# A change to a kernel

A Trainium2 kernel in raw Bass. Each change is traced through the code before it is run; then its result is given, and at the end why.

## The inputs

From the reference program:

~~~python
D_MODEL = 1024
BATCH = 1
SEQ = 1024
DEPTH = 2
N_META = 16
A_HEADS = 8
HEAD_DIM = 64
A_WIDTH = A_HEADS * HEAD_DIM
KV_RANK = 256
IDX_HEADS = 4
IDX_DIM = 64
TOPK_MAX = 256
Q_BLOCK = 128
ROPE_THETA = 500000.0
ROT_DIM = HEAD_DIM // 4
B_HEADS = 8
B_HEAD_DIM = 64
B_WIDTH = B_HEADS * B_HEAD_DIM
DECAY_LORA = 64
AAA_LORA = 64
MV_LORA = 32
GATE_LORA = 160
GN_EPS = 64e-5
FFN_HIDDEN = 4 * D_MODEL
NORM_EPS = 1e-6
A_COLS = A_WIDTH + KV_RANK + IDX_HEADS * IDX_DIM + IDX_DIM + IDX_HEADS
B_COLS = 3 * B_WIDTH + DECAY_LORA + AAA_LORA + GATE_LORA
IN_COLS = A_COLS + B_COLS
kernel_name = "hymba_dsa_rwkv7_hybrid_trunk"
~~~

The reference program's inputs, by name, type and shape:

~~~text
x: float32 [1, 1024, 1024]
meta_tokens: float32 [16, 1024]
norm_mix_pre: float32 [2, 1024]
norm_mix_post: float32 [2, 1024]
norm_ffn_pre: float32 [2, 1024]
norm_ffn_post: float32 [2, 1024]
w_in: float32 [2, 1024, 2916]
mu_shift: float32 [2, 1824]
kv_norm: float32 [2, 256]
w_uk: float32 [2, 256, 64]
w_uv: float32 [2, 256, 64]
idx_k_norm_g: float32 [2, 64]
idx_k_norm_b: float32 [2, 64]
time_w0: float32 [2, 512]
time_w2: float32 [2, 64, 512]
time_a0: float32 [2, 512]
time_a2: float32 [2, 64, 512]
time_g2: float32 [2, 160, 512]
time_k_k: float32 [2, 512]
time_k_a: float32 [2, 512]
time_r_k: float32 [2, 512]
ln_x_w: float32 [2, 512]
ln_x_b: float32 [2, 512]
w_in_vmix: float32 [1, 1024, 32]
mu_vmix: float32 [1, 32]
time_v0: float32 [1, 512]
time_v2: float32 [1, 32, 512]
w_o: float32 [2, 1024, 1024]
w_up: float32 [2, 1024, 4096]
w_down: float32 [2, 4096, 1024]
~~~

## The kernel

This version passes the check below. Parts that the changes do not touch are left out, as marked.

~~~python
from contextlib import ExitStack, contextmanager
import numpy as np
import concourse.bass as bass
from concourse import mybir
F32 = mybir.dt.float32
I32 = mybir.dt.int32
U8 = mybir.dt.uint8
ALU = mybir.AluOpType
ACT = mybir.ActivationFunctionType
P = 128
D = 1024
KT = D // P
SEQ, META = 1024, 16
T = SEQ + META
DEPTH = 2
SLICES, SW = 3, 348
W = SLICES * SW
CH = 64
NCH = -(-T // CH)
ZW = NCH * CH
HEAD = 64
TOPK = 256
KV = 256
FFN = 4 * D
MT_FFN = FFN // P
QB = 128
NQB = -(-T // QB)
FIRST_SEL = TOPK // QB
NSEL = NQB - FIRST_SEL
RING = 4
# ... lines 31 to 36 left out
NZ = 24
# ... lines 38 to 40 left out
UNITS = NZ + KT + MT_FFN + KT * (FFN // D)
# ... lines 42 to 54 left out
ACOL, NA_ = {}, 0
# ... lines 56 to 58 left out
ITEMS = ("u0", "u1", "center", "u2", "kivar", "rot_qi0", "u3", "rot_qi1", "rot_ki", "u4", "u5", "u6", "csq", "u7", "u8",
         "key", "val", "u9", "rot_q0", "rot_q1", "u10", "rot_q2", "rot_q3", "u11", "rot_key",
         *(f"u{n}" for n in range(12, NZ)))
TRI = {name: n % 2 for n, name in enumerate(ITEMS)}
TRI_USES = [sum(t == side for t in TRI.values()) for side in range(2)]
TRI_USE = {name: sum(TRI[m] == TRI[name] for m in ITEMS[:n]) for n, name in enumerate(ITEMS)}
VIRTUAL = [name for name in ITEMS if name[0] != "u"]
ARENA = KT * W + MT_FFN * W
U0, Z0 = 0, KT * W
SC0 = Z0 + NZ * ZW
# ... lines 69 to 75 stand in the diff
X_A0 = Z0 + Z_QI * ZW
X_KK0 = SC0
X_VF0 = X_S0 + 4 * ZW
X_ROWS0 = X_KK0 + 4 * ZW
X_HEADS0 = X_ROWS0 + W
HEADS = 8
HSUM, HSPREAD = 4 * HEADS, 4 * P
# ... lines 83 to 89 stand in the diff
PT0 = SM0 + 4 * W
PTW = 2 * (NQB - 1) * P
assert PT0 + 2 * PTW <= Z0 and NQB * P <= PTW
ATT0 = TAIL0 + 2 * P
QX0 = ATT0 + 4 * P
assert QX0 + P <= TAIL0 + 1048
def chunk_buffers():
# ... lines 97 to 102 left out
    at = {}
    for name, n in sizes.items():
        space = next(s for s in spaces if s[0] + n <= s[1])
        at[name] = space[0]
        space[0] += n
    return at
CB = chunk_buffers()
# ... lines 110 to 155 left out
class Tally:
    def __init__(self, eng, sems, **credit):
        self.eng, self.sems, self.n, self.i, self.per = eng, sems, dict(credit), None, {}
    def value(self, name, more=0):
        n = self.n[name] + more
        return self.i * self.per.get(name, 0) + n if self.i is not None and self.per.get(name, 0) else n
    def next(self, name, more=1):
        self.n[name] = self.n.get(name, 0) + more
        return self.value(name)
# ... lines 165 to 167 left out
    def loop(self, times, **per):
        start = dict(self.n)
        with self.eng.Fori(0, times) as i:
            self.i, self.per = i, per
            for name in per:
                self.n.setdefault(name, 0)
            yield i
            self.i, self.per = None, {}
        for name, n in self.n.items():
            was = start.get(name, 0)
            assert n - was == per.get(name, 0), (name, n - was, per.get(name, 0))
            self.n[name] = was + times * (n - was)
def trunk(nc, h_in, units, small, params, consts, rope, heads, out):
    with ExitStack() as ctx:
        def sb(name, cols, dt=F32):
            return ctx.enter_context(nc.sbuf_tensor(name, [P, cols], dt))
        arena = sb("arena", ARENA)
        ring = sb("ring", RING * D)
# ... lines 186 to 190 left out
        stat = little[:, 7 * NSEL + 4 * NQB:7 * NSEL + 4 * NQB + 20]
        omka = little[:, 7 * NSEL + 4 * NQB + 20:7 * NSEL + 4 * NQB + 24]
        ps = ctx.enter_context(nc.psum_tensor("ps", [P, 8, 512], F32))
        h_dram = nc.dram_tensor("h_scratch", (KT, P, W), F32, kind="Internal").ap()
        att_dram = nc.dram_tensor("att_scratch", (P, 4, W), F32, kind="Internal").ap()
        v_dram = nc.dram_tensor("vfirst_scratch", (4, P, T), F32, kind="Internal").ap()
        names = (
            "dve_done", "act_done",
            "consts_in", "small_in", "h_loaded", "h_stored", "v_stored", "v_in", "att_stored", "att_in",
# ... lines 200 to 206 stand in the diff
            "attn_in", "score_ready", "sm_ready", "prob_ready",
            "pt_ready", "pt_out", "pv_ready", "inv_ready", "att_out", "mask_ready", "mask_spread", "attn_done",
            "lora_in", "lora_ready", "lora_out", "kk_in", "kk_sq", "kk_sums", "kk_max", "kk_inv", "kk_ready", "kk_out", "heads_in",
# ... lines 210 to 212 left out
        S = {n: ctx.enter_context(nc.semaphore(n)) for n in names}
        landed = [ctx.enter_context(nc.semaphore(f"unit_landed{k}")) for k in range(RING)]
        h_landed = [ctx.enter_context(nc.semaphore(f"h_landed{k}")) for k in range(KT)]
        block = ctx.enter_context(nc.Block())
        def tile(base, k=0, n=W, stride=W):
            return arena[:, base + k * stride:base + k * stride + n]
        def four(base, n, stride=ZW):
# ... lines 220 to 228 left out
        def par(l, name, j=0, n=1):
            c = l * NP_ + PCOL[name] + j
            return prm[:, c:c + n]
        def ax(name, a=0, n=None):
            return aux[:, ACOL[name] + a:ACOL[name] + a + (n or AUX[name] - a)]
        def cb(name, n):
            at = CB[name]
            return arena[:, at:at + n] if at < ARENA else ax("cos", at - ARENA, n)
# ... lines 237 to 239 left out
            return ps[:, b, c0:c0 + 4 * n].rearrange("p (g n) -> p g n", g=4)
        def over4(ap):
            return ap.unsqueeze(1).broadcast_to([P, 4, ap.shape[1]])
        ident = const("ident")
        eps_norm, eps_gn = const("eps")[:, 0:1], const("eps")[:, 1:2]
        stage = arena[:, TAIL0:TAIL0 + W]
        rstd = arena[:, TAIL0:TAIL0 + W]
        junk = [arena[:, TAIL0 + 1048 + 264 * j:TAIL0 + 1048 + 264 * (j + 1)].bitcast(U8) for j in range(3)]
        omm = arena[:, TAIL0 + 1840:TAIL0 + 1840 + NZ]
# ... lines 249 to 261 stand in the diff
        pt = lambda u, r: arena[:, PT0 + (u % 2) * PTW + r * (NQB - 1) * P:PT0 + (u % 2) * PTW + PTW]\
            .rearrange("p (b q) -> p b q", q=P)
        rinv = z(Z_KI, 4 * P)
        att_t = arena[:, ATT0:ATT0 + 4 * P].rearrange("p (g q) -> p g q", g=4)
        flat = ps[:, :, :].rearrange("p b n -> p (b n)")
        relu = [arena[:, Z0 + Z_V * ZW + 512 * j:Z0 + Z_V * ZW + 512 * (j + 1)] for j in range(4)]
# ... lines 268 to 276 left out
        def rows(b):
            return min(QB, T - b * QB)
# ... lines 279 to 293 left out
        NLOG = len(logits)
# ... lines 295 to 297 left out
        packed = NQB - 1
        jobs = [(b, g) for b in range(packed) for g in range(4)] + [(packed, 0)]
        SCORES = 2 * (len(jobs) - 1) + 1
        members = lambda b: range(1 if b == packed else 2)
        ends = lambda u: 0 <= u < len(jobs) and (u + 1 == len(jobs) or jobs[u + 1][0] > jobs[u][0])
# ... lines 303 to 305 left out
        turn_at, spread_at, NTURN = {}, {}, 0
        for u in range(len(jobs) + 2):
# ... lines 308 to 310 left out
            if ends(u - 2):
                spread_at[jobs[u - 2][0]] = NTURN
                NTURN += 1
        turn_end = {u: turn_at[u] + len(members(b)) * len(turns(b)) for u, (b, g) in enumerate(jobs)}
        def score_col(u, r):
            if jobs[u][0] < 4:
                return 512 * (2 * (u % 2) + r)
            return 1024 * r
        def score_before(u):
# ... lines 320 to 332 stand in the diff
            def dma(o, i, name):
                nc.gpsimd.dma_start(o, i).then_inc(S[name], 16)
            dma(cst[:, :], consts, "consts_in")
            dma(prm[:, :], params, "consts_in")
# ... lines 337 to 347 stand in the diff
                    dst = z(ORDER[n])[:, 1:W]
                    pool.wait_ge(S["stage_in"], w.next("stage_in"))
                    nc.gpsimd.tensor_tensor(dst, dst, stage[:, 0:W - 1], ALU.add).then_inc(S["z_ready"], 1)
                    w.next("z_ready")
                def rope_on_pool(name, x, j):
                    tmp = rope_tmp[j % 2]
                    pool.wait_ge(S["turned"], w.next("turned"))
                    nc.gpsimd.tensor_tensor(tmp, tmp, ax("sin"), ALU.mult).then_inc(S["pool_done"], 1)
                    w.next("pool_done")
                    nc.gpsimd.tensor_tensor(x, x, ax("cos"), ALU.mult).then_inc(S["pool_done"], 1)
# ... lines 358 to 363 stand in the diff
                rope_on_pool("rot_q1", z(Z_Q + 1), 1)
                add_shifted(10)
                rope_on_pool("rot_q2", z(Z_Q + 2), 2)
# ... lines 367 to 369 left out
                for n in range(12, NZ):
                    add_shifted(n)
                pool.wait_ge(S["z_ready"], w.value("z_ready"))
# ... lines 373 to 375 left out
                for b in range(NQB):
# ... lines 377 to 383 left out
                    pool.wait_ge(S["att_out"], w.next("att_out"))
# ... lines 385 to 387 left out
                pool.wait_ge(S["att_stored"], w.next("att_stored", 16 * NQB))
# ... lines 389 to 392 left out
                dma(head_room, heads, "heads_in")
                dma(four(X_A0, T), att_dram[:, :, 0:T], "att_in")
                if l == 0:
                    pool.wait_ge(S["v_stored"], w.next("v_stored", 64))
                pool.wait_ge(S["mix_ready"], w.next("mix_ready", 5))
                for k in range(KT):
                    dma(h_at(k), h_dram[k] if l else h_in[k], "h_loaded")
# ... lines 400 to 409 stand in the diff
            pool.wait_ge(S["out_stored"], w.next("out_stored", 16 * KT))
        @block.tensor
        def _(pe):
            w = Tally(pe, S)
            mm = nc.tensor.matmul
            def project(count, rhs, first, group=1, ready=None):
                tiles_in = max(2, RING // group)
                visits = tiles_in * group // RING
                with w.loop(count // tiles_in, tile_out=tiles_in) as i:
                    for j in range(tiles_in):
                        pe.wait_ge(S["tile_out"], w.next("tile_out"))
                        b = SLICES * (j % 2)
                        for g in range(group):
                            u = j * group + g
                            pe.wait_ge(landed[u % RING], i * (16 * visits) + 16 * ((first + u) // RING + 1))
                            for k in range(KT):
                                if ready:
                                    pe.wait_ge(S[ready[0]], ready[1] + ready[2][k])
                                for s in range(SLICES):
                                    ins = mm(ps[:, b + s, 0:SW],
                                             ring[:, (u % RING) * D + k * P:(u % RING) * D + (k + 1) * P],
                                             rhs(g * KT + k)[:, slice_(s)],
                                             start=(g == 0 and k == 0), stop=(g == group - 1 and k == KT - 1))
                            ins.then_inc(S["unit_done"], 1)
# ... lines 434 to 445 left out
            def unit(l, n, extra=()):
                name, first = f"u{n}", l * UNITS + n
# ... lines 448 to 452 left out
                for k in range(KT):
# ... lines 454 to 458 left out
                    if k == KT - 1:
                        ins.then_inc(S["unit_done"], 1)
                    for j in extra[2 * k:2 * k + 2]:
                        logit(l, j)
            def logit(l, j):
                b, k0, kn, h = logits[j]
                r, n, at = HEAD * (h % 2), rows(b), l * NLOG + j
                if at >= 2:
                    pe.wait_ge(S["relu_ready"], at - 1)
                mm(ps[0:n, 6 + j % 2, 0:kn], z(Z_QI + h // 2)[r:r + HEAD, b * QB:b * QB + n],
                   z(Z_KI)[r:r + HEAD, k0:k0 + kn], start=True, stop=True).then_inc(S["logit_ready"], 1)
            def turn(l, name, lhs, src):
# ... lines 471 to 473 left out
                for s in range(SLICES):
                    ins = mm(ps[:, b + s, 0:SW], lhs, src[:, slice_(s)], start=True, stop=True)
# ... lines 476 to 481 stand in the diff
                kr = cb4("kr%d" % odd, P)
                kap, rt = kr[:, :, 0:CH], kr[:, :, CH:P]
# ... lines 484 to 487 left out
                def heads(out, lhs, rhs, start=True, stop=True):
# ... lines 489 to 551 left out
            for l in range(DEPTH):
                base = l * UNITS
# ... lines 554 to 621 left out
                for u in range(len(jobs) + 2):
                    if u < len(jobs):
                        b, g = jobs[u]
                        if score_before(u) > 0:
                            pe.wait_ge(S["sm_ready"], l * SCORES + score_before(u))
                        for k0 in range(0, SEL_W[b], 512):
                            kn = min(512, SEL_W[b] - k0)
                            for r in members(b):
                                c = score_col(u, r) + k0
                                if b == packed:
                                    ins = mm(flat[:, c:c + kn], qx, key[:, k0:k0 + kn], start=True, stop=True)
                                else:
                                    h = slice(HEAD * r, HEAD * (r + 1))
                                    ins = mm(flat[:, c:c + kn], z(Z_Q + g)[h, b * QB:(b + 1) * QB],
# ... lines 636 to 641 stand in the diff
                        for r in members(b):
                            pe.wait_ge(S["prob_ready"], w.next("prob_ready"))
                            for k0, kc in turns(b):
                                pe.wait_ge(S["pt_out"], l * NTURN + turned + 1)
                                for kb in range(k0, k0 + kc):
                                    kn = rows(kb)
# ... lines 648 to 652 left out
                    if ends(u - 2):
# ... lines 654 to 656 left out
                        pe.wait_ge(S["pt_out"], l * NTURN + turned + 1)
                        sums = stat[:, 8 * (b % 2):8 * (b % 2) + 8]
                        for g in range(1 if b == packed else 4):
                            for r in range(2):
                                col = 0 if b == packed else 2 * g + r
# ... lines 662 to 679 stand in the diff
                def lora(a, x):
                    nonlocal njob
                    pe.wait_ge(S["lora_out"], w.next("lora_out"))
                    b = SLICES * (njob % 2)
                    for s in range(SLICES):
                        ins = mm(ps[:, b + s, 0:SW], a, x[:, slice_(s)], start=True, stop=True)
# ... lines 686 to 689 left out
                pe.wait_ge(S["lora_out"], w.value("lora_out", 2))
# ... lines 691 to 708 left out
                used = 12 * l
# ... lines 710 to 735 left out
                for g in range(4):
                    if g == 0:
                        pe.wait_ge(S["post_used"], used + 7)
# ... lines 739 to 748 left out
                    pe.wait_ge(S["post_used"], used + 8 + g)
                    for s in range(SLICES):
                        ins = mm(ps[:, s, 0:SW], head_spread(g), head_rows[:, slice_(s)], start=True, stop=True)
                    ins.then_inc(S["spread_ready"], 1)
                pe.wait_ge(S["gate_out"], w.next("gate_out"))
                pe.wait_ge(S["post_used"], used + 12)
                pe.wait_ge(S["att_in"], 16 * (l + 1))
                project(KT, lambda k: tile(X_A0, k, W, ZW) if k < 4 else yv(k - 4), base + NZ,
# ... lines 757 to 765 stand in the diff
            w = Tally(act, S)
            go = nc.scalar.activation
            nc.scalar.sem_inc(S["tile_out"], 2)
            nc.scalar.sem_inc(S["pt_out"], 2)
            nc.scalar.sem_inc(S["lora_out"], 2)
            nc.scalar.sem_inc(S["y_out"], 1)
            for name, n in (("tile_out", 2), ("pt_out", 2), ("lora_out", 2)):
                w.skip(name, n)
            def root(n, b=0):
                act.wait_ge(S["sq_used"], w.value("sq_used", 2))
                go(thirds(rstd), banks(b), ACT.Sqrt, bias=eps_norm, scale=1.0 / n).then_inc(S["root_ready"], 1)
            def squares(count, src, sq, n, b=0, ready=False, landed=False):
                for k in range(count):
                    if landed:
                        act.wait_ge(h_landed[k], 16)
                    if ready:
                        act.wait_ge(S["h_ready"], w.next("h_ready"))
                    act.wait_ge(S["sq_used"], w.next("sq_used"))
                    go(sq[k % 2], src(k), ACT.Square).then_inc(S["sq_ready"], 1)
                root(n, b)
            def copies(count, dst, func=ACT.Copy, group=1):
                with w.loop(count // 2, unit_done=2 * group, tile_out=2) as i:
                    for j in range(2):
                        act.wait_ge(S["unit_done"], w.next("unit_done", group))
                        go(thirds(dst(i * 2 + j)), banks(SLICES * j), func).then_inc(S["tile_out"], 1)
# ... lines 791 to 801 stand in the diff
                    act.wait_ge(S["z_ready"], used)
                go(thirds(stage), banks(tri_bank(name)), ACT.Copy, scale=par(l, "mu", j)).then_inc(tri(name), 1)
                act.wait_ge(tri(name), tri_out(l, name))
                act.sem_inc(S["stage_in"], 1)
            def relus(l, js):
                for j in js:
                    b, k0, kn, h = logits[j]
                    at = l * NLOG + j
                    act.wait_ge(S["logit_ready"], at + 1)
                    if at >= 4:
                        act.wait_ge(S["relu_used"], at - 3)
                    go(relu[j % 4][0:rows(b), 0:kn], ps[0:rows(b), 6 + j % 2, 0:kn], ACT.Relu).then_inc(S["relu_ready"], 1)
            def turned_out(l, name, j):
# ... lines 815 to 817 left out
                go(thirds(rope_tmp[j % 2]), banks(tri_bank(name)), ACT.Copy).then_inc(tri(name), 1)
                act.wait_ge(tri(name), tri_out(l, name))
                act.sem_inc(S["turned"], 1)
# ... lines 821 to 845 left out
            for l in range(DEPTH):
# ... lines 847 to 881 left out
                act.wait_ge(S["virt_done"], virt_at(l, "val"))
                go(thirds(key), banks(tri_bank("key")), ACT.Copy).then_inc(tri("key"), 1)
                c = tri_bank("val")
                go(val[:, 0:8, :], ps[:, c, :].rearrange("p (b d) -> p b d", d=HEAD), ACT.Copy)
                go(val[0:rows(8), 8, :], ps[0:rows(8), c + 1, 0:HEAD], ACT.Copy).then_inc(tri("val"), 1)
# ... lines 887 to 896 left out
                act.wait_ge(S["c_ready"], l + 1)
                for n in range(12, NZ):
                    shifted(l, n)
# ... lines 900 to 913 stand in the diff
                            for k0, kc in turns(b):
                                act.wait_ge(S["pt_ready"], w.next("pt_ready"))
                                kn = rows(k0 + kc - 1)
                                go(pt(u - 1, r)[0:kn, k0:k0 + kc, :],
                                   ps[0:kn, 4 + turned % 2, 0:kc * P].rearrange("p (k q) -> p k q", q=P),
                                   ACT.Copy).then_inc(S["pt_out"], 1)
                                turned += 1
                    if ends(u - 2):
                        n = P if jobs[u - 2][0] == packed else 4 * P
                        act.wait_ge(S["pt_ready"], w.next("pt_ready"))
                        if jobs[u - 2][0]:
# ... lines 925 to 930 stand in the diff
                    go(yv(g), tile(X_KK0, g, W, ZW), ACT.Square).then_inc(S["kk_sq"], 1)
                act.wait_ge(S["attn_done"], w.next("attn_done"))
                go(z(Z_LORA)[0:64], z(Z_LORA)[0:64], ACT.Tanh).then_inc(S["act_done"], 1)
                act.wait_ge(S["act_done"], w.next("act_done"))
                go(z(Z_XG), z(Z_XG), ACT.Sigmoid).then_inc(S["act_done"], 1)
                act.wait_ge(S["act_done"], w.next("act_done"))
                go(z(Z_MISC)[0:32], z(Z_MISC)[0:32], ACT.Sigmoid).then_inc(S["act_done"], 1)
                act.wait_ge(S["act_done"], w.next("act_done"))
                act.sem_inc(S["lora_in"], 1)
                outs = [(dst, name, g) for dst, name in ((X_S0, "w0"), (X_A0, "a0"), (X_Y0, "v0"))[:3 if l else 2]
                        for g in range(4)]
                for j, (dst, name, g) in enumerate(outs):
                    if j == 4:
                        act.wait_ge(S["kk_max"], w.next("kk_max"))
                        go(head_rows, head_rows, ACT.Sqrt).then_inc(S["root_ready"], 1)
                    act.wait_ge(S["lora_ready"], w.next("lora_ready"))
                    go(thirds(tile(dst, g, W, ZW)), banks(SLICES * (j % 2)), ACT.Sigmoid,
                       bias=par(l, name, g), scale=1.0).then_inc(S["lora_out"], 1)
# ... lines 949 to 956 left out
                for g in range(4):
                    act.wait_ge(S["post_used"], 12 * l + g + 1)
                    go(tile(X_KK0, g, W, ZW), yv(g), ACT.Square).then_inc(S["gn_sq"], 1)
                act.wait_ge(S["var_ready"], w.next("var_ready"))
                go(thirds(head_rows), ps[0:HEADS, 0:SLICES, 0:SW], ACT.Sqrt, bias=eps_gn[0:HEADS], scale=1.0 / HEAD)\
                    .then_inc(S["root_ready"], 1)
                for g in range(4):
                    act.wait_ge(S["gate_ready"], w.next("gate_ready"))
                    go(thirds(tile(X_KK0, g, W, ZW)), banks(SLICES), ACT.Copy).then_inc(S["gate_out"], 1)
                copies(KT, lambda k: arena[:, bass.ds(k * W + MIX0, W)])
# ... lines 967 to 978 stand in the diff
        def _(dve):
            v = nc.vector
            for name, n in (("sq_used", 2), ("kk_out", 2), ("s_out", 2)):
                nc.vector.sem_inc(S[name], n)
            w = Tally(dve, S, tile_out=2, s_out=2, y_out=1, kk_out=2)
            def do(ins):
                ins.then_inc(S["dve_done"], 1)
                dve.wait_ge(S["dve_done"], w.next("dve_done"))
            def normed(l, gain):
                dve.wait_ge(S["root_ready"], w.next("root_ready"))
                do(v.reciprocal(rstd, rstd))
                for k in range(KT):
                    v.scalar_tensor_tensor(tile(U0, k), h_at(k), par(l, gain, k), rstd, ALU.mult, ALU.mult)\
                        .then_inc(S["u_ready"], 1)
                w.skip("u_ready", KT)
                dve.wait_ge(S["u_ready"], w.value("u_ready"))
            def sum_squares(src):
                for k in range(KT):
                    dve.wait_ge(S["tile_out"], w.next("tile_out"))
                    do(v.tensor_tensor(sq_one if k else sq_sum, src(k), src(k), ALU.mult))
                    if k:
                        do(v.tensor_tensor(sq_sum, sq_sum, sq_one, ALU.add))
                dve.sem_inc(S["sq_ready"], 1)
            def add_normed(l, src, gain, res):
                dve.wait_ge(S["root_ready"], w.next("root_ready"))
                do(v.reciprocal(rstd, rstd))
                scaled = []
                for k in range(KT + 1):
                    if k < KT:
                        v.scalar_tensor_tensor(src(k), src(k), par(l, gain, k), rstd, ALU.mult, ALU.mult)\
                            .then_inc(S["dve_done"], 1)
                        scaled.append(w.next("dve_done"))
                    if k == 0:
                        dve.wait_ge(S["h_loaded"], res_loaded)
                    else:
                        dve.wait_ge(S["dve_done"], scaled[k - 1])
                        v.tensor_tensor(h_at(k - 1), res(k - 1), src(k - 1), ALU.add).then_inc(S["h_ready"], 1)
                w.skip("h_ready", KT)
                dve.wait_ge(S["h_ready"], w.value("h_ready"))
            def rope(l, name, x, tmp):
                dve.wait_ge(S["virt_done"], virt_at(l, name))
                v.tensor_tensor(thirds(tmp), banks(tri_bank(name)), thirds(ax("sin")), ALU.mult).then_inc(tri(name), 1)
# ... lines 1021 to 1026 stand in the diff
                done = []
                for j, b in enumerate(blocks):
                    n, c = rows(b), slice(b - FIRST_SEL, b - FIRST_SEL + 1)
                    if j >= len(junk):
                        dve.wait_ge(S["dve_done"], done[j - len(junk)])
                    v.tensor_scalar(junk[j % 3][0:n, 0:SEL_W[b]], sc(b)[0:n], trial[0:n, c], None,
                                    ALU.is_ge, ALU.add, accum_out=count[0:n, c]).then_inc(S["dve_done"], 1)
                    done.append(w.next("dve_done"))
                dve.wait_ge(S["dve_done"], done[-1])
# ... lines 1036 to 1083 left out
            def dve_operands(w, i, odd):
                at = bass.ds(i * CH, CH)
# ... lines 1086 to 1147 left out
            for l in range(DEPTH):
# ... lines 1149 to 1205 left out
                for u in range(len(jobs) + 3):
                    if u < len(jobs):
# ... lines 1208 to 1212 left out
                        for r in members(b):
                            at = 16 + 2 * (u % 2) + r
# ... lines 1215 to 1219 left out
                        first, blocks, per_job = {0: (0, [2, 3], 1), 1: (0, [2, 3], 1), 2: (2, [4, 5], 2),
# ... lines 1221 to 1236 left out
                    if ends(u - 1):
                        b = jobs[u - 1][0]
                        sums = stat[:, 8 * (b % 2):8 * (b % 2) + (1 if b == packed else 8)]
# ... lines 1240 to 1257 left out
                        dve.sem_inc(S["att_out"], 1)
# ... lines 1259 to 1297 left out
                v.tensor_tensor(k4, k4, y4, ALU.mult).then_inc(S["dve_done"], 1)
# ... lines 1299 to 1330 left out
                for g in range(4):
# ... lines 1332 to 1334 left out
                    if g == 0:
                        dve.wait_ge(S["root_ready"], w.next("root_ready"))
# ... lines 1337 to 1339 left out
                dve.sem_inc(S["gn_inv"], 1)
# ... lines 1341 to 1343 left out
                dve.sem_inc(S["mix_ready"], 1)
                for g in range(4):
                    y = yv(g)
                    dve.wait_ge(S["spread_ready"], w.next("spread_ready"))
                    v.scalar_tensor_tensor(thirds(y), thirds(y), par(l, "lnw", g), banks(0), ALU.mult, ALU.mult)\
                        .then_inc(S["post_used"], 1)
                    dve.wait_ge(S["post_used"], w.next("post_used"))
                    do(v.scalar_tensor_tensor(y, y, par(l, "lnb", g), bonus(g), ALU.add, ALU.add))
                    dve.wait_ge(S["gate_out"], w.next("gate_out"))
                    v.tensor_tensor(y, y, gate(g), ALU.mult).then_inc(S["mix_ready"], 1)
# ... lines 1354 to 1366 stand in the diff
    import numpy as _np
    import concourse.bacc as _bacc
    from concourse import mybir as _mybir
# ... lines 1370 to 1372 left out
    h = _np.concatenate([f["meta_tokens"], f["x"][0], zeros(W - T, D)], axis=0).T.reshape(KT, P, W)
# ... lines 1374 to 1384 left out
    units = _np.concatenate([blocks(w) for l in range(DEPTH)
                             for w in (columns(l), f["w_o"][l], f["w_up"][l], f["w_down"][l])], axis=0)
    def small(l):
# ... lines 1388 to 1419 left out
~~~

## The check

Each version is built for the chip and then run in the instruction-level simulator with its race detector on. The run must end, and the outputs must be finite and agree with the reference within bounds. A version can fail by a data race, a semaphore race, a deadlock, NaN or inf, wrong values, a read of memory that it has not written, or a refusal by the build. The simulator fills memory that was never written with NaN and refuses most reads of bytes that still belong to an earlier tile. The race detector takes semaphore waits and drains, with what follows from them, as order. Queue order serves between TensorE's matmuls and transposes, except in the row-tile case below; on another engine it does not order a compute instruction's write after an earlier compute instruction's read, whatever the distance. It also counts as data races, when nothing orders them, two engines on one PSUM bank and 32-partition quadrant, reads included; two matmuls from different row tiles of one tiling mode into one bank and quadrant; and two Pool instructions in which different Q7 cores both read or both write the same 16 partitions, the cores being counted from each operand's start partition. A wait on an engine's compute instruction covers its earlier compute instructions. Most reads of SBUF or PSUM bytes last written under another tensor's name are refused, padding included.

## Change 1, to the kernel above

~~~diff
--- before.py
+++ after.py
@@ -69,7 +69,16 @@
 SEL_W = [min(P * (b + 1), T) for b in range(NQB)]
 SC_AT = [sum(SEL_W[FIRST_SEL:b]) for b in range(NQB)]
 TAIL0 = SC0 + sum(SEL_W[FIRST_SEL:])
-HID0 = KT * W
+SPLIT, HALF = W // 2, W // 4
+SQUARES = FFN // D
+PRODUCTS = 7
+PAIRS = 2 * SQUARES * KT // 2
+TU0 = KT * W
+HID0 = TU0 + 6 * W
+WS0 = HID0 + KT * W
+TH0 = WS0 + 4 * W
+OUT0 = TH0 + 6 * W
+assert OUT0 + KT * W <= ARENA and 8 * 4 * P <= 4 * W
 assert TAIL0 + 1840 + NZ <= ARENA
 X_S0 = U0
 X_Y0 = Z0 + Z_Q * ZW
@@ -83,7 +92,8 @@
 assert X_VF0 + 3 * T <= Z0 and X_HEADS0 + HSUM + HSPREAD <= ARENA
 MIX0 = Z0 + Z_R * ZW
 H0 = MIX0 + KT * W
-SQ0 = H0 + KT * W
+SQ0 = Z0
+assert WS0 + 4 * W <= H0
 KEY0 = Z0 + Z_C * ZW
 VAL0 = Z0 + (Z_C + 1) * ZW
 SM0 = U0
@@ -200,7 +210,8 @@
             "out_stored",
             "unit_done",
             "tile_out", "z_ready",
-            "sq_ready", "sq_used", "root_ready", "u_ready", "h_ready", "mix_ready", "hid_ready",
+            "sq_ready", "sq_used", "root_ready", "u_ready", "h_ready", "mix_ready",
+            "products", "acc_free", "first_out", "sums_ready", "weights_ready",
             "tri0", "tri1", "virt_done", "stage_in", "omm_ready", "ki_sq", "ki_root", "ki_normed", "csq_ready", "c_root",
             "c_ready", "turned", "roped", "pool_done", "var_ready", "wi_ready",
             "idx_in", "logit_ready", "relu_ready", "relu_used",
@@ -249,13 +260,30 @@
         mask01 = arena[:, TAIL0:TAIL0 + 2 * P]
         h_at = lambda k: tile(H0, k)
         mix_at = lambda k: tile(MIX0, k)
-        f_at = lambda k: tile(U0, k)
+        f_at = lambda k: tile(OUT0, k)
         sq_at = [tile(SQ0, j) for j in range(2)]
         zsq = [z(22), z(23)]
         ki_sq, ki_rstd, c_rstd = z(20), z(21), z(20)
         rope_tmp = [z(16), z(17)]
         sq_sum, sq_one = ax("cos", 0, W), ax("cos", W, W)
-        res_at = lambda k: tile(HID0, k)
+        res_at = lambda k: tile(U0, k)
+        acc_at = lambda n: ps[:, 2 * (n % 4):2 * (n % 4) + 2, 0:HALF]
+        first_of, u_sum = ax("w2a2", 0, SPLIT), ax("w2a2", SPLIT, SPLIT)
+        def side_of(base, k, side):
+            return arena[:, base + k * W + side * SPLIT:base + k * W + (side + 1) * SPLIT]
+        def parts(base, k0, k1, side):
+            return arena[:, base + k0 * W:base + k1 * W].rearrange("p (k n) -> p k n", n=W)[:, :, side * SPLIT:(side + 1) * SPLIT]
+        def t_at(base, i, k0, k1):
+            at = base + (0, 1, None, 2)[i - 1] * 4 * SPLIT
+            return arena[:, at + k0 * SPLIT:at + k1 * SPLIT].rearrange("p (k n) -> p k n", n=SPLIT)
+        def w_sum(p, i):
+            at = WS0 + (p % 2) * 4 * 4 * P + (i - 1) * 4 * P
+            return arena[:, at:at + 4 * P]
+        def pair_slots(q, j):
+            pos = NZ + KT + 2 * j + q * KT
+            return pos, pos % RING, pos % RING + 1
+        halves = lambda ap: ap.rearrange("p (s n) -> p s n", s=2)
+        sums_of = lambda l, q: 6 * ((SQUARES + 1) * l + q)
         key = tile(KEY0)
         val = arena[:, VAL0:VAL0 + NQB * HEAD].rearrange("p (b d) -> p b d", d=HEAD)
         sm = [[tile(SM0, 2 * j + r) for r in range(2)] for j in range(2)]
@@ -320,13 +348,22 @@
             return 2 * (u - 1) if jobs[u][0] < 4 else 2 * u
         @block.sync
         def _(sp):
-            for k in range(RING):
-                sp.dma_start(ring[:, k * D:(k + 1) * D], units[k]).then_inc(landed[k], 16)
-            with sp.Fori(1, DEPTH * UNITS // RING) as i:
-                for k in range(RING):
-                    sp.wait_ge(S["unit_done"], i * RING + (k + 1 - RING))
-                    sp.dma_start(ring[:, k * D:(k + 1) * D],
-                                 units[bass.ds(i * RING + k, 1)].rearrange("a p n -> (a p) n")).then_inc(landed[k], 16)
+            def source(at):
+                l, pos = divmod(at, UNITS)
+                if pos < NZ + KT:
+                    return at
+                q, i = divmod(pos - NZ - KT, 2 * KT)
+                first = l * UNITS + NZ + KT
+                return first + KT * q + i if i < KT else first + MT_FFN + SQUARES * (i - KT) + q
+            for at in range(DEPTH * UNITS):
+                k = at % RING
+                if at >= RING:
+                    l, pos = divmod(at - RING, UNITS)
+                    if pos < NZ + KT:
+                        sp.wait_ge(S["unit_done"], l * (NZ + KT) + pos + 1)
+                    else:
+                        sp.wait_ge(S["products"], PRODUCTS * (l * PAIRS + (pos - NZ - KT) // 2 + 1))
+                sp.dma_start(ring[:, k * D:(k + 1) * D], units[source(at)]).then_inc(landed[k], 16)
         @block.gpsimd
         def _(pool):
             w = Tally(pool, S)
@@ -337,11 +374,15 @@
             for k in range(KT):
                 nc.gpsimd.dma_start(h_at(k), h_in[k]).then_inc(h_landed[k], 16)
             for l in range(DEPTH):
-                dma(ax("w2a2", 0, NA_ - 2 * W), small[l], "small_in")
                 if l:
                     for k in range(KT):
                         pool.wait_ge(S["h_ready"], w.next("h_ready"))
+                        if k == 0:
+                            dma(ax("w2a2", 0, NA_ - 2 * W), small[l], "small_in")
                         dma(h_dram[k], h_at(k), "h_stored")
+                else:
+                    dma(ax("w2a2", 0, NA_ - 2 * W), small[l], "small_in")
+                if l:
                     pool.wait_ge(S["h_stored"], w.next("h_stored", 16 * KT))
                 dma(ax("cos", 0, 2 * W), rope, "small_in")
                 def add_shifted(n):
@@ -358,6 +399,20 @@
                     pool.wait_ge(S["pool_done"], w.next("pool_done"))
                     nc.gpsimd.tensor_tensor(x, x, tmp, ALU.add).then_inc(S["roped"], 1)
                     w.next("roped")
+                def weight_sums(l, q, j):
+                    p = l * PAIRS + q * KT // 2 + j
+                    pos, a, b = pair_slots(q, j)
+                    quarter = lambda k, right: ring[:, k * D + right * 4 * P:k * D + (right + 1) * 4 * P]
+                    for k in (a, b):
+                        pool.wait_ge(landed[k], 16 * ((l * UNITS + pos) // RING + 1))
+                    if p >= 2:
+                        pool.wait_ge(S["products"], PRODUCTS * (p - 1))
+                    for i, x, y, op in ((1, quarter(b, 0), quarter(b, 1), ALU.add),
+                                        (2, w_sum(p, 1), quarter(a, 0), ALU.subtract),
+                                        (3, quarter(a, 0), quarter(b, 0), ALU.subtract),
+                                        (4, quarter(a, 1), w_sum(p, 2), ALU.subtract)):
+                        nc.gpsimd.tensor_tensor(w_sum(p, i), x, y, op).then_inc(S["weights_ready"], 1)
+                        pool.wait_ge(S["weights_ready"], w.next("weights_ready"))
                 pool.wait_ge(S["small_in"], 32 * (l + 1))
                 add_shifted(3)
                 rope_on_pool("rot_q0", z(Z_Q), 0)
@@ -400,10 +455,14 @@
                 for k in range(KT):
                     pool.wait_ge(S["h_ready"], w.next("h_ready"))
                     dma(h_dram[k], h_at(k), "h_stored")
-                pool.wait_ge(S["h_stored"], w.next("h_stored", 16 * KT))
-                pool.wait_ge(S["unit_done"], (l + 1) * UNITS - (FFN // D - 1))
-                for k in range(KT):
-                    dma(res_at(k), h_dram[k], "h_loaded")
+                for q in range(2 * SQUARES):
+                    for j in range(KT // 2):
+                        weight_sums(l, q, j)
+                    if q == 2 * SQUARES - 2:
+                        pool.wait_ge(S["h_stored"], w.next("h_stored", 16 * KT))
+                        pool.wait_ge(S["products"], PRODUCTS * (l * PAIRS + (2 * SQUARES - 1) * KT // 2))
+                        for k in range(KT):
+                            dma(res_at(k), h_dram[k], "h_loaded")
             for k in range(KT):
                 pool.wait_ge(S["h_ready"], w.next("h_ready"))
                 dma(out[k], h_at(k), "out_stored")
@@ -476,6 +535,40 @@
                 ins.then_inc(S["virt_done"], 1)
             def out_of(l, name):
                 pe.wait_ge(tri(name), tri_out(l, name))
+            def seven(l, q, j):
+                p = l * PAIRS + q * KT // 2 + j
+                pos, a, b = pair_slots(q, j)
+                raw, t = (U0, TU0) if q % 2 == 0 else (HID0, TH0)
+                have = sums_of(l, 0 if q % 2 == 0 else 1 + q // 2)
+                quarter = lambda k, right: ring[:, k * D + right * 4 * P:k * D + (right + 1) * 4 * P]
+                upper, lower = (lambda k, side: side_of(raw, k, side)), (lambda k, side: side_of(raw, 4 + k, side))
+                t_ = lambda i: (lambda k: t_at(t, i, k, k + 1)[:, 0])
+                fresh = j == 0 and (q == 0 or q % 2 == 1)
+                def product(i, lhs, rhs, sums=0, weights=0, ready=None):
+                    n = PRODUCTS * p + i
+                    if n >= 4:
+                        pe.wait_ge(S["acc_free"], n - 3)
+                    if fresh and sums:
+                        pe.wait_ge(S["sums_ready"], have + sums)
+                    if weights:
+                        pe.wait_ge(S["weights_ready"], 4 * p + weights)
+                    for k in range(KT // 2):
+                        if ready:
+                            pe.wait_ge(S["u_ready"], ready + k)
+                        for s in range(2):
+                            ins = mm(acc_at(n)[:, s], lhs[:, k * P:(k + 1) * P], rhs(k)[:, s * HALF:(s + 1) * HALF],
+                                     start=(k == 0), stop=(k == KT // 2 - 1))
+                    ins.then_inc(S["products"], 1)
+                for k in (a, b):
+                    pe.wait_ge(landed[k], 16 * ((l * UNITS + pos) // RING + 1))
+                first = 2 * KT * l + KT + 1 if fresh and q == 0 else None
+                product(0, quarter(a, 0), lambda k: upper(k, 0), sums=1 if q else 0, ready=first)
+                product(1, quarter(a, 1), lambda k: lower(k, 0), sums=3 if q else 0, ready=first and first + 4)
+                product(2, w_sum(p, 2), t_(2), sums=4, weights=2)
+                product(3, w_sum(p, 3), lambda k: upper(k, 1), sums=5, weights=3)
+                product(4, w_sum(p, 1), t_(1), weights=1)
+                product(5, quarter(b, 1), t_(4), sums=6)
+                product(6, w_sum(p, 4), lambda k: lower(k, 1), weights=4)
             def pe_chunk(w, odd):
                 bh, kh, vh, m, mt, x, off, bm, akt, s_, u_, lb, lk = (
                     cb4(n) for n in ("bh", "kh", "vh", "m", "mt", "x", "off", "bm", "akt", "s", "u", "lb", "lk"))
@@ -636,6 +729,18 @@
                                              key[h, k0:k0 + kn], start=True, stop=True)
                                 if k0 + kn == SEL_W[b]:
                                     ins.then_inc(S["score_ready"], 1)
+                    if 2 <= u:
+                        b, g = jobs[u - 2]
+                        if g == 0 and b >= 2:
+                            pe.wait_ge(S["att_out"], l * NQB + b - 1)
+                        pe.wait_ge(S["pt_out"], 2 + l * NTURN + turn_end[u - 2])
+                        for kb in range(b + 1):
+                            kn = rows(kb)
+                            for r in range(2):
+                                ins = mm(ps[HEAD * r:HEAD * (r + 1), 6 + b % 2, g * P:(g + 1) * P], val[0:kn, kb, :],
+                                         pt(u, 0 if b == packed else r)[0:kn, kb, :], start=(kb == 0), stop=(kb == b))
+                        if ends(u - 2):
+                            ins.then_inc(S["pv_ready"], 1)
                     if 1 <= u <= len(jobs):
                         b, g = jobs[u - 1]
                         turned = turn_at[u - 1]
@@ -662,18 +767,6 @@
                                 ins = mm(ps[HEAD * r:HEAD * (r + 1), 4 + turned % 2, g * P:(g + 1) * P],
                                          sums[:, col:col + 1].broadcast_to([P, HEAD]), ident, start=True, stop=True)
                         ins.then_inc(S["pt_ready"], 1)
-                    if 2 <= u:
-                        b, g = jobs[u - 2]
-                        if g == 0 and b >= 2:
-                            pe.wait_ge(S["att_out"], l * NQB + b - 1)
-                        pe.wait_ge(S["pt_out"], 2 + l * NTURN + turn_end[u - 2])
-                        for kb in range(b + 1):
-                            kn = rows(kb)
-                            for r in range(2):
-                                ins = mm(ps[HEAD * r:HEAD * (r + 1), 6 + b % 2, g * P:(g + 1) * P], val[0:kn, kb, :],
-                                         pt(u, 0 if b == packed else r)[0:kn, kb, :], start=(kb == 0), stop=(kb == b))
-                        if ends(u - 2):
-                            ins.then_inc(S["pv_ready"], 1)
                 pe.wait_ge(S["pt_out"], 2 + (l + 1) * NTURN)
                 pe.wait_ge(S["lora_in"], w.next("lora_in"))
                 njob = 0
@@ -757,9 +850,9 @@
                         ready=("mix_ready", 5 * l, (1, 1, 1, 1, 2, 3, 4, 5)))
                 norm_sums(1, [sq_sum])
                 norm_sums(KT, sq_at)
-                project(MT_FFN, lambda k: tile(U0, k), base + NZ + KT, ready=("u_ready", 2 * KT * l + KT, range(1, KT + 1)))
-                pe.wait_ge(S["hid_ready"], w.next("hid_ready"))
-                project(KT, lambda k: tile(HID0, k), base + NZ + KT + MT_FFN, group=FFN // D)
+                for q in range(2 * SQUARES):
+                    for j in range(KT // 2):
+                        seven(l, q, j)
                 norm_sums(1, [sq_sum])
         @block.scalar
         def _(act):
@@ -791,11 +884,11 @@
                         w.skip("tile_out", 1)
             def plain(l, n):
                 name = f"u{n}"
-                act.wait_ge(S["unit_done"], l * UNITS + n + 1)
+                act.wait_ge(S["unit_done"], l * (NZ + KT) + n + 1)
                 go(thirds(z(ORDER[n])), banks(tri_bank(name)), ACT.Copy).then_inc(tri(name), 1)
             def shifted(l, n):
                 name, j = f"u{n}", ORDER[n]
-                act.wait_ge(S["unit_done"], l * UNITS + n + 1)
+                act.wait_ge(S["unit_done"], l * (NZ + KT) + n + 1)
                 go(thirds(z(j)), banks(tri_bank(name)), ACT.Copy, scale=omm[:, j:j + 1])
                 used = l * NSHIFT + shifted_before(n)
                 if used:
@@ -900,14 +993,6 @@
                 w.skip("unit_done", NZ)
                 turned = 0
                 for u in range(len(jobs) + 2):
-                    if u < len(jobs):
-                        b, g = jobs[u]
-                        for r in members(b):
-                            c = 8 * (b % 2) + 2 * g + r
-                            x, at = sm[u % 2][r][:, 0:SEL_W[b]], 16 + 2 * (u % 2) + r
-                            act.wait_ge(S["sm_ready"], w.next("sm_ready"))
-                            go(x, x, ACT.Exp, scale=-1.0, bias=stat[:, at:at + 1],
-                               accum_out=stat[:, c:c + 1]).then_inc(S["prob_ready"], 1)
                     if 1 <= u <= len(jobs):
                         b, g = jobs[u - 1]
                         for r in members(b):
@@ -925,6 +1010,14 @@
                             act.wait_ge(S["att_out"], l * NQB + jobs[u - 2][0])
                         go(rinv[:, 0:n], ps[:, 4 + turned % 2, 0:n], ACT.Copy).then_inc(S["pt_out"], 1)
                         turned += 1
+                    if u < len(jobs):
+                        b, g = jobs[u]
+                        for r in members(b):
+                            c = 8 * (b % 2) + 2 * g + r
+                            x, at = sm[u % 2][r][:, 0:SEL_W[b]], 16 + 2 * (u % 2) + r
+                            act.wait_ge(S["sm_ready"], w.next("sm_ready"))
+                            go(x, x, ACT.Exp, scale=-1.0, bias=stat[:, at:at + 1],
+                               accum_out=stat[:, c:c + 1]).then_inc(S["prob_ready"], 1)
                 w.skip("pt_out", turned)
                 for g in range(4):
                     act.wait_ge(S["kk_in"], w.next("kk_in"))
@@ -967,12 +1060,11 @@
                 w.skip("sq_used", 1)
                 root(D)
                 squares(KT, h_at, sq_at, D, ready=True)
-                early = MT_FFN // 2
-                assert HID0 + early * W <= H0
-                copies(early, lambda k: arena[:, bass.ds(k * W + HID0, W)], ACT.Relu)
-                act.wait_ge(S["h_stored"], w.next("h_stored", 16 * KT * (1 if l == 0 else 2)))
-                copies(MT_FFN - early, lambda k: arena[:, bass.ds(k * W + (HID0 + early * W), W)], ACT.Relu)
-                copies(KT, lambda k: arena[:, bass.ds(k * W + U0, W)], group=FFN // D)
+                for p in range(l * PAIRS, (l + 1) * PAIRS):
+                    act.wait_ge(S["products"], PRODUCTS * p + 1)
+                    if p:
+                        act.wait_ge(S["acc_free"], PRODUCTS * (p - 1) + 3)
+                    go(halves(first_of), acc_at(PRODUCTS * p), ACT.Copy).then_inc(S["first_out"], 1)
                 w.skip("sq_used", 1)
                 root(D)
         @block.vector
@@ -1021,6 +1113,72 @@
                 do(v.tensor_tensor(x, x, ax("cos"), ALU.mult))
                 dve.wait_ge(tri(name), tri_out(l, name))
                 do(v.tensor_tensor(x, x, tmp, ALU.add))
+            def operand_sums(raw, t, i, k0, k1, last=True):
+                b11, b12 = parts(raw, k0, k1, 0), parts(raw, k0, k1, 1)
+                b21, b22 = parts(raw, 4 + k0, 4 + k1, 0), parts(raw, 4 + k0, 4 + k1, 1)
+                if i == 1:
+                    ins = v.tensor_tensor(t_at(t, 1, k0, k1), b12, b11, ALU.subtract)
+                elif i == 2:
+                    ins = v.tensor_tensor(t_at(t, 2, k0, k1), b22, t_at(t, 1, k0, k1), ALU.subtract)
+                elif i == 3:
+                    ins = v.tensor_tensor(b12, b22, b12, ALU.subtract)
+                else:
+                    ins = v.tensor_tensor(t_at(t, 4, k0, k1), b21, t_at(t, 2, k0, k1), ALU.subtract)
+                do(ins)
+                if last:
+                    dve.sem_inc(S["sums_ready"], 1)
+            def quarters(l, q, j):
+                p = l * PAIRS + q * KT // 2 + j
+                base = HID0 if q % 2 == 0 else OUT0
+                c = [[halves(side_of(base, 2 * j + k, side)) for side in range(2)] for k in range(2)]
+                n = PRODUCTS * p
+                m1, m2, m6, m7, m5, m4, m3 = (acc_at(n + i) for i in range(PRODUCTS))
+                first, u = halves(first_of), halves(u_sum)
+                def add(o, x, y, used=0):
+                    do(v.tensor_tensor(o, x, y, ALU.add))
+                    if used:
+                        dve.sem_inc(S["acc_free"], used)
+                def rectified(x):
+                    do(v.scalar_tensor_tensor(x, x, 0.0, x, ALU.max, ALU.mult))
+                def squared(k):
+                    do(v.tensor_tensor(sq_sum if (j, k) == (0, 1) else sq_one, f_at(2 * j + k), f_at(2 * j + k), ALU.mult))
+                    if (j, k) != (0, 1):
+                        do(v.tensor_tensor(sq_sum, sq_sum, sq_one, ALU.add))
+                fresh = q % 2 == 0 or q == 1
+                if not fresh:
+                    dve.wait_ge(S["products"], n + 1)
+                    add(c[0][0], c[0][0], m1)
+                dve.wait_ge(S["products"], n + 2)
+                dve.wait_ge(S["first_out"], p + 1)
+                add(c[0][0], first if fresh else c[0][0], m2, 2)
+                if q % 2 == 0:
+                    rectified(c[0][0])
+                dve.wait_ge(S["products"], n + 3)
+                add(c[0][1] if fresh else u, first, m6, 1)
+                if not fresh:
+                    add(c[0][1], c[0][1], u)
+                dve.wait_ge(S["products"], n + 4)
+                add(u, c[0][1] if fresh else u, m7, 1)
+                if not fresh:
+                    add(c[1][1], c[1][1], u)
+                    add(c[1][0], c[1][0], u)
+                dve.wait_ge(S["products"], n + 5)
+                add(c[1][1], u if fresh else c[1][1], m5)
+                add(c[0][1], c[0][1], m5, 1)
+                dve.wait_ge(S["products"], n + 6)
+                add(c[1][0], u if fresh else c[1][0], m4, 1)
+                if q % 2 == 0:
+                    rectified(arena[:, base + (2 * j + 1) * W:base + (2 * j + 2) * W])
+                    if j == 3:
+                        dve.sem_inc(S["sums_ready"], 1)
+                if q == 2 * SQUARES - 1:
+                    squared(1)
+                dve.wait_ge(S["products"], n + 7)
+                add(c[0][1], c[0][1], m3, 1)
+                if q % 2 == 0:
+                    rectified(c[0][1])
+                if q == 2 * SQUARES - 1:
+                    squared(0)
             count, pos, best, cand, trial, acc, one_ = (sel[:, j * NSEL:(j + 1) * NSEL] for j in range(7))
             best_i, cand_i, acc_i, trial_i, ones_i = (a.bitcast(I32) for a in (best, cand, acc, trial, one_))
             def count_ge(blocks):
@@ -1354,13 +1512,32 @@
                 sum_squares(mix_at)
                 res_loaded = w.next("h_loaded", 16 * KT)
                 add_normed(l, mix_at, "mix_post", h_at)
-                normed(l, "ffn_pre")
-                with w.loop(MT_FFN, tile_out=1, dve_done=1) as i:
-                    dve.wait_ge(S["tile_out"], w.next("tile_out"))
-                    x = arena[:, bass.ds(i * W + HID0, W)]
-                    do(v.tensor_tensor(x, x, x, ALU.mult))
-                dve.sem_inc(S["hid_ready"], 1)
-                sum_squares(f_at)
+                dve.wait_ge(S["root_ready"], w.next("root_ready"))
+                do(v.reciprocal(rstd, rstd))
+                for k in range(KT):
+                    v.scalar_tensor_tensor(tile(U0, k), h_at(k), par(l, "ffn_pre", k), rstd, ALU.mult, ALU.mult)\
+                        .then_inc(S["u_ready"], 1)
+                    w.next("u_ready")
+                    if k == KT // 2 - 1:
+                        dve.wait_ge(S["u_ready"], w.value("u_ready"))
+                        dve.sem_inc(S["sums_ready"], 1)
+                        operand_sums(U0, TU0, 1, 0, 4)
+                dve.wait_ge(S["u_ready"], w.value("u_ready"))
+                dve.sem_inc(S["sums_ready"], 1)
+                for i in (2, 3, 4):
+                    operand_sums(U0, TU0, i, 0, 4)
+                for q in range(2 * SQUARES):
+                    for j in range(KT // 2):
+                        quarters(l, q, j)
+                        if q % 2 == 0 and j == 1:
+                            if q == 0:
+                                dve.wait_ge(S["h_stored"], 16 * KT * (1 + 2 * l))
+                            dve.sem_inc(S["sums_ready"], 1)
+                            operand_sums(HID0, TH0, 1, 0, 4)
+                        if q % 2 == 0 and j >= 2:
+                            for i in (2, 3, 4):
+                                operand_sums(HID0, TH0, i, 2 * j - 4, 2 * j - 2, last=j == 3)
+                dve.sem_inc(S["sq_ready"], 1)
                 res_loaded = w.next("h_loaded", 16 * KT)
                 add_normed(l, f_at, "ffn_post", res_at)
 def kernel(**inputs):
~~~

### Trace

1. Hunks in order.
- Layout: TU0, HID0, WS0, TH0, OUT0 are new, and SQ0 moves to Z0.
- Semaphores: `hid_ready` is dropped; `products`, `acc_free`, `first_out`, `sums_ready`, `weights_ready` are added.
- Views: `f_at` goes to OUT0 and `res_at` to U0; `acc_at` takes two banks; first_of and u_sum sit in aux, from the start of "w2a2" on.
- SP: the ring loads are unrolled, with a `source` permutation.
- Pool: the `small` load of layer 1 is delayed, weight sums are added, and the residual load moves.
- PE: `seven` replaces both FFN projections, and PV moves ahead of the turns.
- ACT: `unit_done` counts are rebased to 32 per layer, Exp moves after the turn copies, and the FFN copies become a `first_of` copy.
- DVE: `operand_sums` and `quarters` replace square and sum_squares.

2. Layout. W=1044, ZW=17*64=1088, ARENA=40W=41760. U0=0, TU0=8W=8352, HID0=14W=14616, WS0=22W=22968, TH0=26W=27144, OUT0=32W=33408. OUT0+8W=41760 meets the assert. The weight sums need 4096 of 4176 columns. t_at stores T1, T2, T4, 3*2088=6264=6W. The sizes fit.

3. Ring. UNITS=96. For q=0, j=0, pos=32 gives slots 0,1; j=1 gives pos 34, slots 2,3. Both slots of a pair share `(l * UNITS + pos) // RING`. Unit 36 refills slot 0 after position 32, waiting `products` >= 7, the end of pair 0. Its source is up tile 4. Position 40 (q=1 of the kernel) maps to first+32+0, down unit of output 0, group 0; position 41 to +4. This matches the old order, output-major with group 4. The last pair is p=63 within layer 0, whose products end at 7*64=448? PAIRS is 2*4*8//2=32, so the last p is 31 and the count ends at 224. Corrected; layer 1 starts at 224, as `l * PAIRS` says.

4. `unit_done`. Only NZ+KT=32 increments remain per layer, and SP and ACT now use that base. ACT skips 24 and its `copies(KT)` adds 8. `tile_out`: credit 2 plus 8 per layer, and PE takes 8 in the printed project call. Balanced.

5. Algebra. S1=A21+A22, S2=S1-A11, S3=A11-A21, S4=A12-S2; T1=B12-B11, T2=B22-T1, T3=B22-B12 (in place), T4=B21-T2. The products come as m1, m2, m6, m7, m5, m4, m3. Fresh case: C11=m1+m2; C12=m1+m6+m5+m3; C22=m1+m6+m7+m5; C21=m1+m6+m7+m4, the plus sign matching the reversed T4. The non-fresh case accumulates the same terms. The formulas hold.

6. `sums_ready`. U yields six increments: upper tiles, T1, lower tiles, T2, T3, T4. PE waits 4, 5 and 6 for T2, T3 and T4; T1 is covered by 4. HID at q=0: j=1 gives 7 and 8, the middle of j=3 gives 9, then 10, 11, 12. q=1 has have=6 and waits 7, 9, 10, 11, 12. Consistent. HID is rewritten in q=2 only after `products` >= n+2, past all q=1 reads.

7. WS0 starts inside the mix region. Could Pool overwrite mix too early? It reaches weight_sums after all eight `h_ready` waits, which cover the DVE reads of mix. Its second buffer pair waits `PRODUCTS * (p - 1)`. No race. TH0 and OUT0 cross h; `dve.wait_ge(S["h_stored"], 16 * KT * (1 + 2 * l))` is 128, then 384, equal to all stores so far, before any TH write.

8. PSUM slots. Product n waits `acc_free` >= n-3 from n=4 on. DVE frees 2,1,1,1,1,1=7 per pair, in product order. ACT refills first_of after `acc_free >= PRODUCTS * (p - 1) + 3`, which follows DVE's last read of `first`. So PE against the readers is ordered.

9. Do the two readers collide? For `fresh = q % 2 == 0 or q == 1` DVE takes m1 through first_of, and reads only m2 and later products. Pairs 0..7 (q=0,1) are clean here, and so is q=2, pairs 8..11.

10. At q=3, j=0, p=12, n=84, `fresh` is false. DVE runs `dve.wait_ge(S["products"], n + 1)` and then `add(c[0][0], c[0][0], m1)`, a read of acc_at(84): 84%4=0, banks 0 and 1, all 128 partitions. ACT runs `act.wait_ge(S["products"], PRODUCTS * p + 1)`, the same value 85, then `acc_at(PRODUCTS * p)` through Copy: banks 0 and 1 again. ACT's other wait is `acc_free` >= 80, from pair 11's early frees. DVE waits `first_out` only after its m1 add, and ACT waits nothing that this add raises. Neither order is imposed. The Trainium skill's PSUM page says ScalarE-read with VectorE-read of one bank and quadrant raises a collision and gives wrong data. This is a finding; it recurs at every pair of q=3, 5, 7.

11. Norm scratch against OUT0. SC0=8352+24*1088=34464; the SEL_W sum from 384 to 1040 is 5264; TAIL0=39728. rstd is [39728, 40772). f_at(6) is [39672, 40716) and f_at(7) starts at 40716. After FFN, `root(D)` writes rstd over live f_at(6) and the first 56 columns of f_at(7). The values are destroyed, ordered by `sq_ready` and `sq_used`. A second finding, met later.

12. The same overlap in add_normed: iteration 6 issues the scaling of src(6), writing rstd's bytes, when DVE has waited only for scaled[4]. Scaling 5 still reads rstd. That is an unordered write after read, a race too.

13. h_at against f_at in that loop: h_at(i) falls on f tiles already added, and the wait on scaled[i] covers those earlier adds. Closed for the range of H0 that the asserts allow.

14. SQ0=Z0 overlaps TU0, but T1 is written after `root_ready`, when the norm matmuls have read sq_at. The w2a2 bytes serve first_of in FFN; the layer 1 load waits for an `h_ready` given after `root_ready` of the last norm, which follows all quarters. Ordered.

15. Attention. PE in iteration u now does scores(u), PV(u-2), turns(u-1); ACT does turn copies(u-1), then Exp(u). Turns(u-1) need Exp(u-1), done one iteration earlier; PV(u-2) needs the copies of ACT's iteration u-1. ACT's copies at u need PE's turns at u, which do not need Exp(u). No cycle shows in the printed lines; DVE's waits there are left out.

16. Weighing: the build shows no visible refusal and the semaphore counts balance. The m1 reads by ACT and DVE at pair 12 of layer 0 lack any order and come first; the rstd overlap follows at the end of layer 0 with its own race and wrong values. The forecast is a data race, a PSUM bank conflict between two readers.

Verdict before the run: it fails with a data race (chance of passing: 3 in 100).

### Result

The version failed with a data race.

~~~text
PsumBankConflict: PSUM bank conflict (core 0): DVE READ(ps) and the earlier Activation READ(ps) both use PSUM bank 0, partitions 0-31, and nothing orders them: the earlier instruction is Activation instruction #666 and engine DVE is only synchronized with Activation instructions through #665.
Prior Instruction I-20468 : ACT Activation wait:S[acc_free]>=80 out=[dt.float32@aux_set:[[4008, 128], [1, 522]]] in=[dt.float32@ps_set:[[4096, 128], [512, 2], [1, 261]], 0, 1, 0] func=ActivationFunctionType.Copy  update:S[first_out]++1
Current Instruction I-23736 : DVE TensorTensor wait:S[products]>=85 out=[dt.float32@arena_set+33408:[[41760, 128], [1, 522]]] in=[dt.float32@arena_set+33408:[[41760, 128], [1, 522]], dt.float32@ps_set:[[4096, 128], [512, 2], [1, 261]]] op=AluOpType.add  update:S[dve_done]++1
~~~

## Trying a fix

Step 10 found it: Activation #666 holds `acc_free` >= 80, DVE `products` >= 85, both reading product 84 in bank 0. DVE must take m1 from `first_of` after `first_out`. Steps 11 and 12 found the overwritten outputs, so the last norm gets `rstd` space outside OUT0.

~~~diff
--- before.py
+++ after.py
@@ -267,4 +267,5 @@
         rope_tmp = [z(16), z(17)]
         sq_sum, sq_one = ax("cos", 0, W), ax("cos", W, W)
+        ffn_rstd = tile(TU0, 2)
         res_at = lambda k: tile(U0, k)
         acc_at = lambda n: ps[:, 2 * (n % 4):2 * (n % 4) + 2, 0:HALF]
@@ -865,7 +866,7 @@
             for name, n in (("tile_out", 2), ("pt_out", 2), ("lora_out", 2)):
                 w.skip(name, n)
-            def root(n, b=0):
+            def root(n, b=0, dst=rstd):
                 act.wait_ge(S["sq_used"], w.value("sq_used", 2))
-                go(thirds(rstd), banks(b), ACT.Sqrt, bias=eps_norm, scale=1.0 / n).then_inc(S["root_ready"], 1)
+                go(thirds(dst), banks(b), ACT.Sqrt, bias=eps_norm, scale=1.0 / n).then_inc(S["root_ready"], 1)
             def squares(count, src, sq, n, b=0, ready=False, landed=False):
                 for k in range(count):
@@ -1067,5 +1068,5 @@
                     go(halves(first_of), acc_at(PRODUCTS * p), ACT.Copy).then_inc(S["first_out"], 1)
                 w.skip("sq_used", 1)
-                root(D)
+                root(D, dst=ffn_rstd)
         @block.vector
         def _(dve):
@@ -1092,11 +1093,11 @@
                         do(v.tensor_tensor(sq_sum, sq_sum, sq_one, ALU.add))
                 dve.sem_inc(S["sq_ready"], 1)
-            def add_normed(l, src, gain, res):
+            def add_normed(l, src, gain, res, inv=rstd):
                 dve.wait_ge(S["root_ready"], w.next("root_ready"))
-                do(v.reciprocal(rstd, rstd))
+                do(v.reciprocal(inv, inv))
                 scaled = []
                 for k in range(KT + 1):
                     if k < KT:
-                        v.scalar_tensor_tensor(src(k), src(k), par(l, gain, k), rstd, ALU.mult, ALU.mult)\
+                        v.scalar_tensor_tensor(src(k), src(k), par(l, gain, k), inv, ALU.mult, ALU.mult)\
                             .then_inc(S["dve_done"], 1)
                         scaled.append(w.next("dve_done"))
@@ -1147,6 +1148,6 @@
                 fresh = q % 2 == 0 or q == 1
                 if not fresh:
-                    dve.wait_ge(S["products"], n + 1)
-                    add(c[0][0], c[0][0], m1)
+                    dve.wait_ge(S["first_out"], p + 1)
+                    add(c[0][0], c[0][0], first)
                 dve.wait_ge(S["products"], n + 2)
                 dve.wait_ge(S["first_out"], p + 1)
@@ -1540,5 +1541,5 @@
                 dve.sem_inc(S["sq_ready"], 1)
                 res_loaded = w.next("h_loaded", 16 * KT)
-                add_normed(l, f_at, "ffn_post", res_at)
+                add_normed(l, f_at, "ffn_post", res_at, ffn_rstd)
 def kernel(**inputs):
     import numpy as _np
~~~

Only ACT now reads m1 from PSUM; DVE reads its copy, and the third `acc_free` count of the pair still guards reuse. The last root lies at [10440, 11484), clear of U0, of both square tiles ending at 10440, and of every output tile. The T2 reads there end before `sq_ready`. No count changes. Left-out attention code with its new order, and the delayed layer 1 load, are the remaining risk, so a pass is likely but not certain. Chance of passing: 78 in 100.

The patched version passed the check.

The pass confirms that the two parts of the patch together satisfy the check. The patch cures the fault: ACT alone still reads `m1` from PSUM. The first add of a pair that is not fresh gives up its overlap with ACT's copy of that product. The `ffn_rstd` part was not tested alone, so the overlap it mends rests on the layout arithmetic, and the patched version was not run on a chip. The later `first_out` wait is now redundant for such pairs.

## Why change 1 failed

The deciding rule, on the Trainium skill's PSUM page and in the message, is that accesses by two engines to one bank and 32-partition quadrant conflict when nothing orders them, two reads included. Before the change ACT alone read the FFN products, and DVE waited for `tile_out` and worked on the SBUF copies. By that page an overlap on a trn2 chip raises `PSUM_COLLISION` and mostly gives the readers wrong data; this kernel on a chip was not run.

The trace in hindsight. The forecast before the run was right, and step 10 decided it. One slip in step 1 does not touch the verdict: `HID0` is not new, since the diff removes `HID0 = KT * W` and moves it to `TU0 + 6 * W`. Step 11's overlap recounts: `rstd` reaches 40772, 56 columns into `f_at(7)`. The patched version keeps `rstd` there for the other norms and gives the last one `ffn_rstd`, which starts where T1 ends (8352 + 2088 = 10440) and is clear of OUT0. The harm of steps 11 and 12 was not seen in a run, since the bank conflict stopped the check first. Step 13 claims more than the printed lines give: the assert `WS0 + 4 * W <= H0` bounds H0 only from below, the wait on `scaled[i]` covers the adds only up to i-2, and H0 itself rests on Z_R, left out. Step 7's claim that WS0 starts inside the mix region rests on Z_R as well. Step 15 leaves DVE's attention waits unseen; the pass shows no fault there that the check reports.

To carry over. When a change makes one engine copy a PSUM product to SBUF for reuse, check every branch of the other engine's code for a direct access to the same bank and quadrant, whatever the bytes, that nothing orders against the copy: a shared wait on the producing matmul does not order the two engines against each other.
